# A change to a kernel

A Trainium2 kernel in raw Bass. Each change is traced through the code before it is run; then its result is given, and at the end why.

## The inputs

From the reference program:

~~~python
D_MODEL = 1024
BATCH = 1
SEQ = 256
DEPTH = 2
CHUNK = 64
EPS = 1e-6
HEAD_DIM = 64
ATTN_WIDTH = D_MODEL // 2
ATTN_HEADS = ATTN_WIDTH // HEAD_DIM
ROPE_DIM = HEAD_DIM // 4
ROPE_THETA = 500000.0
IDX_HEADS = 4
IDX_DIM = 64
IDX_SCALE = (IDX_DIM ** -0.5) * (IDX_HEADS ** -0.5)
TOPK_MAX = 256
QBLOCK = 64
CONV_WIDTH = D_MODEL // 2
CONV_GROUPS = 8
CONV_K = 3
N_BRANCH = 2
MLP_HIDDEN = 4 * D_MODEL
PROJ_SIZES = (ATTN_WIDTH, ATTN_WIDTH, ATTN_WIDTH, IDX_HEADS * IDX_DIM, IDX_DIM, IDX_HEADS,
              CONV_WIDTH, CONV_WIDTH, CONV_WIDTH, N_BRANCH * D_MODEL)
IN_COLS = sum(PROJ_SIZES)
DEPTH_2 = 1
N_HEADS_A = 8
N_KV_A = 2
GROUP_A = N_HEADS_A // N_KV_A
N_HEADS_B = 8
WINDOW = 128
WIN_BLOCK = 128
T5_BUCKETS = 32
T5_MAX_DIST = 128
GRID_W = 64
NA_ROWS = 8
NA_COLS = 16
PEER_HEADS = 8
PEER_KEYS = 128
N_EXPERTS = PEER_KEYS * PEER_KEYS
PEER_QDIM = 256
PEER_HALF = PEER_QDIM // 2
PEER_TOPK = 16
PEER_CHUNK = 128
NEG = -1e30
W_QA = N_HEADS_A * HEAD_DIM
def setup_inputs(seed=0):
    out = dict(first_inputs(seed))
    for name, value in second_inputs(seed + 1).items():
        if name != "x":
            out[name + "_2"] = value
    return out
def setup_inputs(seed=0):
    import zlib
    import numpy as np
    out = dict(_drawn_inputs(seed))
    spreads = {}
    factors = {'norm1_g_2': 4.387,
     'sink_a_2': 64.0,
     'out_norm_a_2': 58.667,
     'out_norm_b_2': 51.328,
     'final_g_2': 23.235,
     'norm2_g_2': 13.419}
    for name, (base, spread) in spreads.items():
        noise = np.random.default_rng([zlib.crc32(name.encode()), seed]).standard_normal(out[name].shape)
        drawn = base * np.exp(spread * noise) if base else spread * noise
        out[name] = __import__('jax').numpy.asarray(drawn.astype(out[name].dtype))
    for name, factor in factors.items():
        out[name] = (out[name] * factor).astype(out[name].dtype)
    return out
~~~

## The kernel

This version passes the check below. Parts that the changes do not touch are left out, as marked.

~~~python
import math
import numpy as np
from contextlib import ExitStack
import concourse.bass as bass
from concourse import mybir
F32 = mybir.dt.float32
F32R = mybir.dt.float32r
U32 = mybir.dt.uint32
ALU = mybir.AluOpType
ACT = mybir.ActivationFunctionType
AX = mybir.AxisListType
ENG = mybir.EngineType
P = 128
T, D = 256, 1024
NT, KD = T // P, D // P
LAYERS = 2
H, DH = 8, 64
W = H * DH
KW = W // P
# ... lines 20 to 29 left out
GRID_W, NA_ROWS, NA_COLS = 64, 8, 16
ROWS = T // GRID_W
PH, PK, PT = 8, 128, 16
BIAS_W = T + P
T5_W = BIAS_W + P
NA_DR = 2 * ROWS - 1
ROOT_GUESS = float(0x5F3759DF)
BIG = 1e30
OUT_OF_BLOCK = -3.0e38
TAKEN = -3.4e38
PIECE = 1024
# ... lines 41 to 46 stand in the diff
ADA_PER_LAYER = ADA_GROUPS // LAYERS
N_MIXER2 = 18 + KD
N_QUERY = 2 * PH
N_PIECES = LAYERS * N_LAYER + N_MIXER2 + N_QUERY + 2 * PK
SEL_PIECES = 8
FIRST = PH * SEL_PIECES + RING
assert KH - 4 == ADA_PER_LAYER * KD + 4 and KD % ADA_RING == 0
class Line:
    def __init__(self, eng, sem):
        self.eng, self.sem, self.n, self.seen = eng, sem, 0, {}
    def wait(self, *marks):
        for mark in marks:
            if mark is None:
                continue
            sem, value = mark
            if isinstance(value, int):
                if self.seen.get(sem.name, 0) >= value:
                    continue
                self.seen[sem.name] = value
            self.eng.wait_ge(sem, value)
    def done(self, instruction):
        instruction.then_inc(self.sem, 1)
        self.n += 1
        return self.sem, self.n
    def go(self, marks, method, *args, **kw):
        self.wait(*marks)
        return self.done(method(*args, **kw))
    def restart(self):
        self.n, self.seen = 0, {}
def build(nc, stream, x_in, gains2, gain_cols, conv_w, w_ada, b_ada, c_cols, kept_in, rope_in, na_mask_in,
          t5_in, t5_hot, rpb_pad, sinks, sub_keys, gain_out, out):
    ctx = ExitStack()
    with ctx:
        def sb(c, name, shape, dt=F32):
            return c.enter_context(nc.sbuf_tensor(name, shape, dt))
        def sem(name):
            return ctx.enter_context(nc.semaphore(name))
        t5_dram = nc.dram_tensor("t5_by_distance", [1, H * T5_W], F32, kind="Internal").ap()
        t5_rows = nc.dram_tensor("t5_rows", [P, H * T5_W], F32, kind="Internal").ap()
        rpb_rows = nc.dram_tensor("rpb_rows", [GRID_W, H * NA_DR * P], F32, kind="Internal").ap()
# ... lines 87 to 92 left out
        u_hi = sb(ctx, "u_hi", [P, KD, T], F32R)
        u_lo = sb(ctx, "u_lo", [P, KD, T], F32R)
# ... lines 95 to 98 left out
        ident, iota, iota16 = kept[:, 0:P], kept[:, P:2 * P], kept[:, 2 * P:2 * P + PT]
# ... lines 100 to 104 left out
        one, one_r = sb(ctx, "one", [P, 1]), sb(ctx, "one_r", [P, 1], F32R)
        c_col = c_col[:, :]
        bank = [ctx.enter_context(nc.psum_tensor(f"bank{i}", [P, 512], F32)) for i in range(8)]
# ... lines 108 to 113 left out
        s_kept, s_cw, s_rope, s_c = (sem(n) for n in (
            "s_kept", "s_cw", "s_rope", "s_c"))
        s_t5, s_t5w, s_t5b, s_na, s_gain2, s_sink, s_naw, s_sk = (sem(n) for n in (
# ... lines 117 to 120 left out
        s_ahi, s_alo = sem("s_ada_hi"), sem("s_ada_lo")
# ... lines 122 to 129 left out
        s_park, s_back, s_out = sem("s_park"), sem("s_back"), sem("s_out")
# ... lines 131 to 140 left out
        PE = Line(nc.tensor, sem("s_pe"))
        AC = Line(nc.scalar, sem("s_ac"))
        VE = Line(nc.vector, sem("s_ve"))
        lines = (PE, AC, VE)
        compute = bass.OrderedEngineSet([ENG.PE, ENG.Activation, ENG.DVE])
        V, S, M, G = nc.vector, nc.scalar, nc.tensor, nc.gpsimd
# ... lines 147 to 150 left out
        def split_hi(c):
            s = c % RING
            nc.scalar.wait_ge(landed[s], dyn(16) + 16 * (c // RING + 1))
            if c >= RING:
                nc.scalar.wait_ge(s_used, dyn(RING) + (c - RING + 1))
            nc.scalar.activation(w_hi[:, s, :], raw[:, s, :], ACT.Copy).then_inc(s_hi, 1)
        def split_lo(c):
            s = c % RING
            nc.vector.wait_ge(s_hi, dyn(RING) + (c + 1))
            nc.vector.tensor_tensor(w_lo[:, s, :], raw[:, s, :], w_hi[:, s, :].bitcast(F32),
                                    ALU.subtract).then_inc(s_split, 1)
        def split(c):
            split_hi(c)
            split_lo(c)
        def next_piece(last=False):
            c = at["piece"]
            at["piece"] = c + 1
            if not last:
                split(c + AHEAD)
            nc.tensor.wait_ge(s_split, dyn(RING) + (c + 1))
            return c % RING
        def used(instruction):
            instruction.then_inc(s_used, 1)
            return s_used, dyn(RING) + at["piece"]
        def mm3(o, lh, ll, rh, rl, start, stop):
# ... lines 176 to 190 stand in the diff
            n = dyn(RING) + at["piece"]
            for k in range(KD):
                PE.wait(*ready[k])
                w = slice(k * P, (k + 1) * P)
                for o, s in zip(outs, slots):
                    i = mm3(o, w_hi[:, s, w], w_lo[:, s, w], u_hi[:, k, :], u_lo[:, k, :], k == 0, k == KD - 1)
                    if k == KD - 1:
                        i.then_inc(s_used, 1)
            return (s_used, n - 1), (s_used, n)
        def piece_a(o, lhs, ks, width, first, final, banks=()):
            s = next_piece()
            for j, k in enumerate(ks):
                for tt in range(NT):
                    if j == 0 and banks:
                        take(banks[tt])
                    lh, ll = (u[:, k, tt * P:(tt + 1) * P] for u in lhs)
                    for n in range(width // 512):
                        col = j * width + n * 512
                        last = final and j == len(ks) - 1
                        i = mm3(o[tt][n], lh, ll, w_hi[:, s, col:col + 512],
                                w_lo[:, s, col:col + 512], first and j == 0, last)
                        if last and width == D:
                            bank_marks[tt][n] = PE.done(i) if tt + n < NT else None
# ... lines 214 to 221 left out
        free = {}
        def take(i):
            PE.wait(*free.get(i, ()))
        def keep_clock(b, n):
            for _ in range(n):
                M.matmul(bank[b][:, :], one_r[:, 0:1].to_broadcast([P, P]), one_r[:, 0:1].to_broadcast([P, 512]),
                         start=True, stop=True, skip_group_check=True)
        def transposes(b, sources, marks):
            take(b)
            PE.wait(*marks)
            for j, src in enumerate(sources):
                i = M.transpose(bank[b][:, j * P:(j + 1) * P], src, ident)
            return PE.done(i)
        def split_bank(src, hi, lo, mark, extra=()):
            m = AC.go((mark, *extra), S.activation, hi, src, ACT.Copy)
            return VE.go((m, mark), V.tensor_tensor, lo, src, hi.bitcast(F32), ALU.subtract), m
        def root(ss, n, m, width=1):
            v, minus_half, y, t = (ss[:, j, 0:n] for j in (1, 2, 3, 4))
            guess = ROOT_GUESS + 0.5 * math.log2(width) * 2 ** 23
            m1 = VE.go((m,), V.tensor_scalar, y.bitcast(U32), v.bitcast(U32), -0.5, guess, ALU.mult, ALU.add)
            m = VE.go((m,), V.tensor_scalar, minus_half, v, -0.5 / width, None, ALU.mult)
            VE.wait(m1)
            marks = [m] * n
            for _ in range(3):
                for i in range(n):
                    c = slice(i, i + 1)
                    marks[i] = VE.go((marks[i],), V.scalar_tensor_tensor, t[:, c], y[:, c], minus_half[:, c], y[:, c],
# ... lines 249 to 264 left out
        def add_chunk(x, tt, n, scale=None):
# ... lines 266 to 292 left out
        def added_and_turned(count, lhs, acc, x, gain, first_bank, scale=None):
            marks, turned, ready = [[None, None], [None, None]], {}, []
            turn_bank = (first_bank, 9 - first_bank, 6, 7, 0, 1, 2, 3)
            def turn(k, tt):
                if tt == 0:
                    take(turn_bank[k])
                PE.wait(marks[tt][k // 4], (s_kept, 16))
# ... lines 300 to 302 left out
            def lower(k):
                src = bank[turn_bank[k]][:, 0:T]
# ... lines 305 to 343 left out
        def attention(tt, nk, q, k, v, bias, bias_mark, buf, o, marks, pairs, sink=None):
            p, pt = buf["p"], buf["pt"]
            mx, nm, sm, ri, es = (buf["rows"][:, j, :] for j in range(5))
            for hp in range(H // 2):
                sbank = buf["score_banks"][hp]
                take(sbank)
                PE.wait(*marks)
                for e, h in enumerate(range(H)[pairs[hp]]):
                    i = M.matmul(bank[sbank][:, e * nk:(e + 1) * nk], q(h), k(h), start=True, stop=True,
                                 skip_group_check=True)
# ... lines 354 to 371 left out
            for h in range(H):
                m1 = AC.go((m,), S.activation, p[:, h, 0:nk], p[:, h, 0:nk], ACT.Exp,
                           bias=nm[:, h:h + 1], accum_out=sm[:, h:h + 1])
                if h % 3 == 2:
                    yield
            if sink is not None:
                m = VE.go((m1, e_m), V.tensor_tensor, sm, sm, es, ALU.add)
# ... lines 379 to 383 left out
            for kt in range(nk // P):
                for g in range(2):
                    b = buf["turn_banks"][n % 2]
                    t = transposes(b, [p[:, h, kt * P:(kt + 1) * P] for h in range(4 * g, 4 * g + 4)],
                                   (m1,))
                    dst = pt[:, kt, 4 * g:4 * g + 4, :]
                    src = bank[b][:, :].rearrange("p (h n) -> p h n", h=4)
                    if n % 2:
                        e1 = VE.go((t, buf.get("pt_free")), V.tensor_copy, dst, src)
                    else:
                        e1 = AC.go((t, buf.get("pt_free")), S.activation, dst, src, ACT.Copy)
                    free[b] = (e1,)
# ... lines 396 to 400 left out
            PE.wait(*buf["pt_marks"].values())
            b = buf["turn_banks"][0]
            take(b)
            for h in range(H):
                for kt in range(nk // P):
                    i = M.matmul(bank[b][:, h * DH:(h + 1) * DH], pt[:, kt, h, :], v(kt, h),
                                 start=kt == 0, stop=kt == nk // P - 1, skip_group_check=True)
            t = PE.done(i)
            buf["pt_free"] = t
            yield
            m = VE.go((t, m), V.tensor_tensor, o.rearrange("p (h d) -> p h d", h=H),
                      bank[b][:, :].rearrange("p (h d) -> p h d", h=H),
                      ri.unsqueeze(2).to_broadcast([P, H, DH]), ALU.mult)
            free[b] = (m,)
            buf["done"] = m
# ... lines 416 to 421 left out
        ph1 = ctx.enter_context(ExitStack())
# ... lines 423 to 425 left out
        buf = {"p": space[:, 0:2, :].rearrange("p a (h n) -> p (a h) n", n=T),
               "pt": space[:, 2:4, :].rearrange("p a (h n) -> p a h n", n=P),
               "rows": sb(ph1, "rows", [P, 5, H]), "score_banks": (0, 1, 2, 3), "turn_banks": (6, 7)}
        o_sb = sb(ph1, "o_sb", [P, NT, W])
        qT, kT = sb(ph1, "qT", [P, KW, T]), sb(ph1, "kT", [P, KW, T])
        v_sb = sb(ph1, "v_sb", [P, NT, W])
        gains_b = sb(ph1, "gains_b", [P, 2, D])
        gate1 = sb(ph1, "gate1", [P, D])
        gcol = sb(ph1, "gcol", [P, 2, KD])
        acol = sb(ph1, "acol", [P, 4, KD])
        st2, sst = sb(ph1, "st2", [P, 6, NT]), sb(ph1, "sst", [P, 2, 6, NT])
        ph1a = ph1.enter_context(ExitStack())
        rope_t = sb(ph1a, "rope", [P, 2, T])
        rc_rs = sb(ph1a, "rc_rs", [P, 4, T])
        RC, RS = rc_rs[:, 0, :], rc_rs[:, 1, :]
        cw_all = sb(ph1a, "cw_all", [P, LAYERS, KW * TAPS])
        cw = sb(ph1a, "cw", [P, KW, TAPS])
        gate = sb(ph1a, "gate", [P, 2 * KD, T])
        iqT, ikT = sb(ph1a, "iqT", [P, 2, T]), sb(ph1a, "ikT", [P, T])
        iw = sb(ph1a, "iw", [P, NT, IH])
        work = sb(ph1a, "work", [P, 2, T])
        score, sbias = sb(ph1a, "score", [P, NT, T]), sb(ph1a, "sbias", [P, NT, T])
        top8 = sb(ph1a, "top8", [P, 8])
        rot = sb(ph1a, "rot", [P, 2, 2 * T])
        R, R2 = sb(ph1a, "R", [P, T])[:, :], sb(ph1a, "R2", [P, T])[:, :]
        cc = sb(ph1a, "cc", [P, 2, 2 * T])
        prod = sb(ph1a, "prod", [P, KW, T + TAPS - 1])
        yc = sb(ph1a, "yc", [P, KW, T])
        o_hi, o_lo = sb(ph1a, "o_hi", [P, KW, T], F32R), sb(ph1a, "o_lo", [P, KW, T], F32R)
        y_hi, y_lo = sb(ph1a, "y_hi", [P, KW, T], F32R), sb(ph1a, "y_lo", [P, KW, T], F32R)
        relu = qT[:, 0:2, :]
        ada_raw = gate[:, :, :].rearrange("p (s a) n -> p s (a n)", s=ADA_RING)
        ada_acc = space[:, 0:ADA_PER_LAYER, :]
        ada_hi = y_hi[:, :, :].rearrange("p a n -> p (a n)")
        ada_lo = y_lo[:, :, :].rearrange("p a n -> p (a n)")
        ada_row = o_sb[0:1, :, :].rearrange("p a n -> p (a n)")
        c_act = c_tmp[:, 1, :]
        def load_first(s):
            nc.sync.dma_start(raw[:, s, :], stream[s]).then_inc(landed[s], 16)
        nc.sync.dma_start(kept[:, :], kept_in).then_inc(s_kept, 16)
        for tt in range(NT):
# ... lines 467 to 481 left out
        t5 = buf["p"][0:DH, 2, 0:H]
        t5_row = buf["p"][0:H, 3:5, :].rearrange("p a n -> p (a n)")
# ... lines 484 to 491 left out
        G.dma_start(t5_dram.rearrange("a (h n) -> (a h) n", h=H), t5_row).then_inc(s_t5w, 16)
# ... lines 493 to 495 left out
        for j in range(8):
            after_piece(20 + 2 * j)
            n = GRID_W // 8
# ... lines 499 to 514 left out
        def store_ada(g):
# ... lines 516 to 518 left out
            G.dma_start(ada_dram[g:g + 1, :], b_ada[g:g + 1, :], accum_op=ALU.add).then_inc(s_biased, 16)
# ... lines 520 to 528 left out
        x_marks = [[(s_x[tt], 16)] * 2 for tt in range(NT)]
# ... lines 530 to 532 left out
        PE.wait(ones)
# ... lines 534 to 537 left out
        for k, b in enumerate((5, 0, 1, 2, 3, 6, 7, 4)):
            i = transposes(b, [x[:, tt, k * P:(k + 1) * P] for tt in range(NT)], (*x_marks[0], *x_marks[1], (s_kept, 16)))
            m1 = AC.go((i, (s_kept, 16)), S.activation, u_hi[:, k, :], bank[b][:, 0:T], ACT.Copy,
                       scale=first_gain[:, k:k + 1])
# ... lines 542 to 547 left out
        for tt in range(NT):
            got_sums[0] = squares(x, space_junk, 5, x_marks, tt)
        for layer in range(LAYERS):
            U = (u_hi, u_lo)
            got = {}
            def main_part():
# ... lines 554 to 576 left out
                for tt in range(NT):
                    mv = AC.go((m, got["rm"]), S.activation, v_sb[:, tt, :], bank[tt][:, :], ACT.Copy,
                               scale=rm[:, 0, tt:tt + 1])
# ... lines 580 to 602 left out
                for f in (0, 2):
# ... lines 604 to 617 left out
                    dst = yc[:, f:f + 2, :].rearrange("p a n -> p (a n)")
# ... lines 619 to 622 left out
                def sigmoid_part(f, m):
                    got["gate"] = AC.go((m,), S.activation, gate[:, f:f + 2, :], gate[:, f:f + 2, :], ACT.Tanh,
                                        scale=0.5)
# ... lines 626 to 649 left out
            def rope(d, r, names, cos, sin):
                slot, name = names
                VE.wait((s_rope, 16), got.get("R"))
# ... lines 653 to 667 left out
            def side_part():
# ... lines 669 to 673 left out
                diag = score[:, 0, :].rearrange("p (t n) -> p t n", t=NT)
# ... lines 675 to 681 left out
                PE.wait(m)
# ... lines 683 to 687 left out
                VE.wait((s_rope, 16))
                VE.go((m,), V.tensor_tensor, RC, R, rope_t[:, 0, :], ALU.mult)
                VE.go((m,), V.tensor_tensor, RS, R, rope_t[:, 1, :], ALU.mult)
                got["R"] = VE.go((m,), V.tensor_tensor, R2, R, R, ALU.mult)
# ... lines 692 to 694 left out
                PE.wait(got["ik", 0])
# ... lines 696 to 708 left out
                for tt in range(NT):
                    nk = (tt + 1) * P
                    PE.wait(got["iq", 0, "r"], got["ik", 0, "r"])
                    b = (2, 3)
                    for h in range(IH):
# ... lines 714 to 717 left out
                        i = M.matmul(bank[bb][:, (h // 2) * nk:(h // 2 + 1) * nk],
                                     iqT[r0:r0 + DH, h // 2, tt * P:(tt + 1) * P],
                                     ikT[r0:r0 + DH, 0:nk], start=True, stop=True,
                                     skip_group_check=True)
# ... lines 722 to 734 left out
                    src = sc
                    for r in range(TOPK // 8):
                        m = VE.go((m,), V.max, top8[:, :], src)
                        dst = work[:, r % 2, 0:nk]
                        m = VE.go((m,), V.match_replace, dst, top8[:, :], src, TAKEN)
                        src = dst
# ... lines 741 to 746 left out
                    if tt == layer == 0:
# ... lines 748 to 750 left out
                        S.activation(t5_row, bank[7][0:H, :], ACT.Copy).then_inc(s_t5c, 1)
# ... lines 752 to 763 left out
                VE.wait((s_t5w, 16))
                ready = [got[n, f, "r"] for n in "qk" for f in (0, 2)] + [got["v"]]
# ... lines 766 to 786 left out
            PE.wait(*got["o"], *got["y"])
            merged, u_marks = [], []
            def split_merged(g):
                src = cc[:, g % 2, :].rearrange("p (a n) -> p a n", a=2)
                hi, lo = u_hi[:, 2 * g:2 * g + 2, :], u_lo[:, 2 * g:2 * g + 2, :]
# ... lines 792 to 806 left out
                m = VE.go((ma, got["gate"], got.get(("cc", e))), V.scalar_tensor_tensor, cc[:, e, :],
                          g0, 1.0, bank[pb][:, :], ALU.add, ALU.mult)
# ... lines 809 to 819 left out
            for k in range(KD - held):
                PE.wait(*u_marks[k // 2])
                piece_a(acc, U, (k,), D, k == 0, False)
            PE.wait(*u_marks[-1], *u_marks[-2])
# ... lines 824 to 826 left out
            def up(q, tile, first=False, own=None):
                hi, lo = own or (a_hi[:, q, :], a_lo[:, q, :])
# ... lines 829 to 843 left out
                nc.vector.tensor_copy(hi, relu[:, q, :]).then_inc(s_act, 1)
                nc.vector.wait_ge(s_act, tile * 3 + 2)
                nc.vector.tensor_tensor(lo, relu[:, q, :], hi.bitcast(F32), ALU.subtract).then_inc(s_act, 1)
# ... lines 847 to 855 left out
            def ada_piece(g, k):
# ... lines 857 to 864 left out
                else:
                    nc.vector.wait_ge(s_ada, n)
                    nc.vector.scalar_tensor_tensor(total, ada_raw[:, k % ADA_RING, :], c_act[:, k:k + 1], total,
                                                   ALU.mult, ALU.add).then_inc(s_ada, 1)
            def ada_split(g):
# ... lines 870 to 872 left out
                nc.scalar.activation(ada_hi, total, ACT.Copy).then_inc(s_ahi, 1)
                nc.vector.wait_ge(s_ahi, n + 1)
                nc.vector.tensor_tensor(ada_lo, total, ada_hi.bitcast(F32), ALU.subtract).then_inc(s_alo, 1)
            def ada_sum(g):
# ... lines 877 to 879 left out
                for half in range(2):
                    cols = slice(half * 512, (half + 1) * 512)
                    M.matmul(bank[6 + half][:, :], ones, ada_hi[:, cols], start=True, stop=False,
                             skip_group_check=True)
                    i = M.matmul(bank[6 + half][:, :], ones, ada_lo[:, cols], start=False, stop=True,
                                 skip_group_check=True)
# ... lines 886 to 888 left out
                for half in range(2):
                    i = nc.scalar.activation(ada_row[:, half * 512:(half + 1) * 512], bank[6 + half][0:1, :],
                                             ACT.Copy)
# ... lines 892 to 903 left out
            take(6), take(7)
# ... lines 905 to 921 left out
            for q in range(2):
                up(q, tile0 + KH - 2 + q, own=(o_hi[:, q, :], o_lo[:, q, :]))
# ... lines 924 to 927 left out
            for b in (4, 5):
                free[b] = ((s_act, (layer + 1) * KH * 3),)
            for b in (6, 7):
                free[b] = ((s_row, (layer + 1) * ADA_PER_LAYER),)
            last_tiles = [(a_hi, a_lo, 1), (o_hi, o_lo, 0), (o_hi, o_lo, 1)]
            if layer < LAYERS - 1:
                last_tiles.pop(0)
            last_downs = (len(last_tiles), lambda j, tt: [a[:, last_tiles[j][2], tt * P:(tt + 1) * P] for a in last_tiles[j][0:2]],
                          acc)
            nc.scalar.wait_ge(s_free, (layer + 1) * ADA_PER_LAYER + 1)
            if layer < LAYERS - 1:
                u_ready, x_sums = added_and_turned(*last_downs, x, gains[:, layer + 1, :], 5, mlp_scale)
                got_sums[0] = squares(x, space_junk, 5, x_sums, 1)
                assert at["piece"] == (layer + 1) * N_LAYER
        ph1a.close()
# ... lines 943 to 949 stand in the diff
        rows2 = sb(ph1b, "rows2", [P, 5, H])
        kaT, vaT = sb(ph1b, "kaT", [P, T]), sb(ph1b, "vaT", [P, T])
        va = sb(ph1b, "va", [P, NT, P])
# ... lines 953 to 958 stand in the diff
        G.dma_start(gcol[:, :, :], gain_cols).then_inc(s_gain2, 16)
        row = H * NA_DR * P
        def load_bias_b(half, h):
            G.dma_start(
                bias_b[half * GRID_W:(half + 1) * GRID_W, h, :].rearrange("p (q c) -> p q c", c=GRID_W),
                bass.AP(tensor=rpb_rows.tensor, offset=(h * NA_DR + 1 - half) * P + GRID_W - 1,
                        ap=[[row - 1, GRID_W], [P, BIAS_W // GRID_W], [1, GRID_W]])).then_inc(s_na, 16)
        def load_column(j, g, done):
            G.dma_start(acol[:, j, :], ada_dram[g:g + 1, :].rearrange("a (k p) -> p (a k)", p=P),
                        allow_slow_non_contiguous=True).then_inc(done, 16)
# ... lines 969 to 971 left out
        for n in range(ADA_PER_LAYER * KD):
            load_ada(LAYERS - 1, n)
            if n == 6:
                G.dma_start(na_mask[:, :], na_mask_in).then_inc(s_na, 16)
                G.dma_start(sink[:, :], sinks.partition_broadcast(P)).then_inc(s_sink, 16)
            if n >= 8:
                load_bias_b((n - 8) // H, (n - 8) % H)
            if n == KD + 3:
                G.dma_start(bias_a[:, :, :], bass.AP(tensor=t5_rows.tensor, offset=P - 1,
                                                     ap=[[H * T5_W - 1, P], [T5_W, H], [1, BIAS_W]])
# ... lines 982 to 992 left out
        ada_norm1, ada_rest = (s_ada1, 16 * 2), (s_ada2, 16 * 3)
        got = {}
        def column_scale(j, side):
            return VE.go((side, (s_gain2, 32)), V.scalar_tensor_tensor, acol[:, 2 * j + 1, :],
                         acol[:, 2 * j + 1, :], 1.0, gcol[:, j, :], ALU.add, ALU.mult)
        diag = space[:, 3, 0:NT * P].rearrange("p (t n) -> p t n", t=NT)
        def diagonals(r):
# ... lines 1000 to 1005 stand in the diff
            def lower_tile(k, m, m1):
                ready.append((m1, VE.go((m, m1), V.tensor_tensor, u_lo[:, k, :], hT[:, k % 4, :],
                                        u_hi[:, k, :].bitcast(F32), ALU.subtract)))
            turned = []
            place = [(6, 0), (7, 0), (0, 0), (1, 0), (2, 0), (2, T), (3, 0), (3, T)]
            for k, (b, col) in enumerate(place):
                if col == 0:
                    take(b)
                for tt in range(NT):
                    PE.wait(got["diag", tt], *marks[tt])
                    i = M.matmul(bank[b][:, col + tt * P:col + (tt + 1) * P], src[:, tt, k * P:(k + 1) * P],
                                 diag[:, tt, :], start=True, stop=True, skip_group_check=True)
                turned.append(PE.done(i))
            for k, (b, col) in enumerate(place):
                i = turned[k] if k < 4 else turned[k // 2 * 2 + 1]
                old = ready[k - 4] if k >= 4 else ()
                tile = bank[b][:, col:col + T]
                if k % 2 == on_act:
                    m = AC.go((i, scaled, *old, *marks_b), S.activation, hT[:, k % 4, :], tile,
                              ACT.Identity, bias=acol[:, 2 * j, k:k + 1], scale=acol[:, 2 * j + 1, k:k + 1])
                else:
                    m = VE.go((i, *old, *marks_b), V.tensor_scalar, hT[:, k % 4, :], tile,
                              acol[:, 2 * j + 1, k:k + 1], acol[:, 2 * j, k:k + 1], ALU.mult, ALU.add)
                m1 = AC.go((m,), S.activation, u_hi[:, k, :], hT[:, k % 4, :], ACT.Copy)
                if k >= 4 and col == 0:
                    marks_b.append(m)
                else:
                    free[b] = (m, *marks_b)
                    marks_b.clear()
                late.append((k, m, m1))
                if len(late) > 1:
                    lower_tile(*late.pop(0))
            lower_tile(*late.pop(0))
            return ready
        space_lo = [space[:, 0, 0:512], space[:, 2, 0:512]]
        scaled = column_scale(0, ada_norm1)
        x_marks, g_marks = [[None, None], [None, None]], [[None, None], [None, None]]
        def sum_of(tt, n):
            cols = slice(n * 512, (n + 1) * 512)
            x_marks[tt][n] = add_chunk(x, tt, n, mlp_scale)
            g_marks[tt][n] = VE.go((x_marks[tt][n], (s_gain2, 32)), V.tensor_tensor, xn[:, tt, cols],
                                   x[:, tt, cols], gains_b[:, 0, cols], ALU.mult)
        def sums():
            for tt in range(NT):
                for n in range(2):
                    sum_of(tt, n)
                    square_of(x, 5, x_marks, tt, n)
# ... lines 1053 to 1055 left out
        def square_of(src, row, marks, tt, n):
            cols = slice(n * 512, (n + 1) * 512)
            junk_mark[0] = AC.go((marks[tt][n], junk_mark[0]), S.activation, space_lo[0], src[:, tt, cols], ACT.Square,
                                 accum_out=st[:, row + n, tt:tt + 1])
            return junk_mark[0]
        splits = held_pieces(*last_downs, sums())
        take(5)
# ... lines 1063 to 1065 left out
        VE.wait(m, junk_mark[0])
        m1 = VE.go((m,), V.tensor_tensor, st[:, 0, :], st[:, 5, :], st[:, 6, :], ALU.add)
        m = VE.go((m,), V.tensor_tensor, st[:, 9, :], st[:, 7, :], st[:, 8, :], ALU.add)
        m1 = VE.go((m1,), V.tensor_scalar, st2[:, 1, :], st[:, 0, :], 1.0 / D, EPS, ALU.mult, ALU.add)
# ... lines 1070 to 1078 left out
        U = (u_hi, u_lo)
# ... lines 1080 to 1085 left out
            got["bias_b"] = VE.go(((s_na, 16 * (1 + 2 * H)),), V.tensor_tensor, bb, bb,
                                  na_mask[:, :].unsqueeze(1).to_broadcast([P, 2 * c, GRID_W]), ALU.add)
# ... lines 1088 to 1090 left out
        def unit(tt, kind, q, k, v, bias, bias_mark, o, ready, order, turn_banks, out_bank, limit=None):
# ... lines 1092 to 1094 left out
            for hp, heads in enumerate(order):
                sbank = own["score_banks"][hp % 2]
                take(sbank)
                PE.wait(*(got[name] for name in ready[hp]))
                for e, h in enumerate(range(H)[heads]):
                    i = M.matmul(bank[sbank][:, e * T:(e + 1) * T], q(h), k(h), start=True, stop=True,
                                 skip_group_check=True)
# ... lines 1102 to 1128 left out
            marks = []
            for kt in range(NT):
                for g in range(2):
                    b = turn_banks[g]
                    i = transposes(b, [p[:, h, kt * P:(kt + 1) * P] for h in range(4 * g, 4 * g + 4)], (m1,))
                    dst = pt[:, kt, 4 * g:4 * g + 4, :]
                    src = bank[b][:, :].rearrange("p (h n) -> p h n", h=4)
# ... lines 1136 to 1145 left out
            PE.wait(*marks, got[("vat", "vb")[kind]])
# ... lines 1147 to 1191 left out
        def turned_va():
            take(7)
            PE.wait(got["va"])
# ... lines 1195 to 1243 left out
        def branch_scales(kind, tiles):
            marks = [got["squares", kind, tt] for tt in range(NT)[tiles]]
# ... lines 1246 to 1284 left out
        for tt in range(NT):
            PE.wait(*got["mixed", 0, tt])
# ... lines 1287 to 1308 left out
        split_hi(c + KW - 1)
        next(b1)
        split_lo(c + KW - 1)
        scaled = column_scale(1, ada_rest)
        branch_scales(1, slice(1, 2))
        next(b1)
        PE.wait(*got["mixed", 1, 0])
        for j in range(KW):
            M.wait_ge(s_split, dyn(RING) + (c + j + 1))
            i = out_part(slot[j], KW + j, 0, 0)
        got["out", 0, 0] = PE.done(i)
        add_out(0, 0)
        for j in range(KW):
            if j == KW // 2:
                run(b1)
                square_of(x, 5, x_marks, 0, 0)
            i = out_part(slot[j], KW + j, 0, 1)
# ... lines 1326 to 1331 stand in the diff
                i = out_part(slot[j], KW + j, 1, n)
            i.then_inc(s_used, 1)
# ... lines 1334 to 1339 stand in the diff
                if n:
                    i.then_inc(s_used, 1)
            got["out", 1, n] = (s_used, dyn(RING) + (c + KW)) if n else PE.done(i)
# ... lines 1343 to 1357 stand in the diff
        GROUP = 4
# ... lines 1359 to 1366 stand in the diff
            assert at_tail[0] <= PK * T
            return Z[:, at_tail[0] - n:at_tail[0]]
        scores = tail(PH * 4 * PK).rearrange("p (h n) -> p h n", h=PH)
        hs, hs2, cand, cand2, eq = tail(512), tail(512), tail(512), tail(512), tail(512)
        val = tail(64).rearrange("p (a n) -> p a n", a=4)
        idx = tail(64).rearrange("p (a n) -> p a n", a=4)
        idxf = tail(64).rearrange("p (t s n) -> p t s n", t=2, s=2)
        pick = tail(64).rearrange("p (a n) -> p a n", a=2)
        pick_hl, pick_f = tail(64), tail(64)
# ... lines 1376 to 1394 stand in the diff
                                 qhT[:, 2 * h + side, tt * P:(tt + 1) * P], skT[:, 2 * h + side, :],
                                 start=True, stop=True, skip_group_check=True)
# ... lines 1397 to 1416 stand in the diff
        S.sem_inc(s_z, 2)
        def expert_up(q, tile, exponentials=()):
            nc.tensor.wait_ge(s_z, tile + 1)
            m = piece_b([bank[4 + q][:, 0:T]], *U)
            run(exponentials)
            nc.scalar.wait_ge(*m)
            nc.scalar.activation(Z[:, bass.ds(tile * T, T)], bank[4 + q][:, 0:T],
                                 ACT.Gelu_apprx_tanh).then_inc(s_z, 1)
        def top16(rows_of, m):
            m0 = [m] * len(rows_of)
            for r in range(2):
                half = slice(8 * r, 8 * r + 8)
                if r:
                    for a, (src, spare, v, ix) in enumerate(rows_of):
                        m0[a] = CH.go((m0[a],), V.match_replace, spare, v[:, 0:8], src, TAKEN)
                for a, (src, spare, v, ix) in enumerate(rows_of):
                    m0[a] = CH.go((m0[a],), V.max, v[:, half], spare if r else src)
                for a, (src, spare, v, ix) in enumerate(rows_of):
                    m = CH.go((m0[a],), V.max_index, ix[:, half], v[:, half], spare if r else src)
                yield
            got["chain"] = m
        def select(h):
            m = CH.go((), V.tensor_copy, hs, scores[:, bass.ds(h, 1), :].rearrange("p a n -> p (a n)"))
            for a2 in (0, 2):
                yield from top16([(hs[:, a * PK:(a + 1) * PK], hs2[:, a * PK:(a + 1) * PK],
# ... lines 1442 to 1446 left out
            for tt in range(NT):
                m = CH.go((m,), V.tensor_tensor,
                          cand[:, tt * 256:(tt + 1) * 256].rearrange("p (i j) -> p i j", j=PT),
                          v4[:, tt, 0, :].unsqueeze(2).to_broadcast([P, PT, PT]),
                          v4[:, tt, 1, :].unsqueeze(1).to_broadcast([P, PT, PT]), ALU.add)
# ... lines 1452 to 1468 left out
            ms = [CH.go((m,), V.tensor_tensor, e5[side][:, tt],
                        pick_f[:, 32 * side + PT * tt:32 * side + PT * (tt + 1)].unsqueeze(2).to_broadcast(
                            [P, PT, PT]),
                        iota16.unsqueeze(1).to_broadcast([P, PT, PT]), ALU.is_equal)
# ... lines 1473 to 1483 left out
        with nc.Fori(0, PH, engines=compute) as h:
# ... lines 1485 to 1501 left out
        def weigh():
# ... lines 1503 to 1509 left out
            PE.wait(m)
# ... lines 1511 to 1524 left out
        AC.wait(scores_read)
# ... lines 1526 to 1528 left out
        AC.wait(got["sel"])
        VE.wait(got["sel"])
# ... lines 1531 to 1549 left out
        def maps(g):
            q = g % 2
            M.wait_ge(s_eq, 2 * g + 2)
            M.wait_ge(s_hs, g + 1)
            if g >= 2:
                M.wait_ge(s_m, g - 1)
                M.wait_ge(s_kept_g, g - 1)
# ... lines 1557 to 1562 left out
        def keep(g, n):
            S.wait_ge(s_g, g + 1)
            S.activation(by_tile[:, n:PK, tokens(g)], map_of(g, slice(n, PK)), ACT.Copy).then_inc(s_kept_g, 1)
# ... lines 1566 to 1571 left out
        def up_into_maps(step, tile, kept_groups, new):
            q, cut = tile % 2, T - GROUP * kept_groups
            M.wait_ge(s_z, tile + 1)
# ... lines 1575 to 1596 left out
        for step in range(steps):
            tile, ready = FIRST + step, mapped
# ... lines 1599 to 1620 left out
        M.wait_ge(s_z, PK + 1)
# ... lines 1622 to 1626 left out
        V.wait_ge(s_z, PK + 2)
# ... lines 1628 to 1630 left out
        def weighted(q, tile, read, hi=a_hi, lo=a_lo):
# ... lines 1632 to 1634 left out
            S.activation(hi[:, q, :], zj, ACT.Copy).then_inc(s_ah, 1)
            V.wait_ge(s_ah, tile + 1)
            V.tensor_tensor(lo[:, q, :], zj, hi[:, q, :].bitcast(F32), ALU.subtract).then_inc(s_al, 1)
        def expert_down(q, tile, first=False, last=False):
            weighted(1 - q, tile + 1, dyn(RING) + at["piece"])
            s = next_piece()
            M.wait_ge(s_al, tile + 1)
# ... lines 1642 to 1659 left out
        S.wait_ge(s_used, N_PIECES - PK // 2)
        S.wait_ge(s_al, PK // 2)
# ... lines 1662 to 1671 left out
        VE.wait((s_back, 48))
        marks, done = [[None, None], [None, None]], {}
# ... lines 1674 to 1687 left out
        def last_parts(j, tt):
            M.wait_ge(s_al, PK - 2 + j)
# ... lines 1690 to 1693 left out
        for tt in range(NT):
            for n in range(2):
                cols = slice(n * 512, (n + 1) * 512)
                if n:
                    m1 = AC.go((m, marks[tt][n]), S.activation, yo[:, tt, cols], yo[:, tt, cols], ACT.Copy,
                               scale=st[:, 3, tt:tt + 1])
# ... lines 1700 to 1714 left out
def interleaved(up, down):
    order = [up[0], up[1]]
# ... lines 1717 to 1719 left out
def weight_stream(a):
    parts = []
    cuts = np.cumsum([W, W, W, IH * DH, DH, IH, W, W, W, 2 * D])
    for l in range(LAYERS):
# ... lines 1724 to 1727 left out
        pair = np.stack([pieces_b4(a["w_attn_out"][l]), pieces_b4(a["w_conv_out"][l])], 1)
# ... lines 1729 to 1741 left out
def kept_table(gains):
    row = np.arange(P, dtype=np.float32)
# ... lines 1744 to 1812 left out
~~~

## The check

Each version is built for the chip and then run in the instruction-level simulator with its race detector on. The run must end, and the outputs must be finite and agree with the reference within bounds. A version can fail by a data race, a semaphore race, a deadlock, NaN or inf, wrong values, a read of memory that it has not written, or a refusal by the build. The simulator fills memory that was never written with NaN and refuses most reads of bytes that still belong to an earlier tile.

## Change 1, to the kernel above

~~~diff
--- before.py
+++ after.py
@@ -41,6 +41,7 @@
 RING = 4
 AHEAD = 3
 U_SHIFT, U_REST = 56, 8
+U_WIDE = T + 16
 N_LAYER = 59 + 2 * KH
 ADA_GROUPS = 6
 ADA_RING = 4
@@ -176,15 +177,16 @@
             M.matmul(o, lh, rh, start=start, stop=False, skip_group_check=True)
             M.matmul(o, lh, rl, start=False, stop=False, skip_group_check=True)
             return M.matmul(o, ll, rh, start=False, stop=stop, skip_group_check=True)
-        def piece_b(o, rhs_hi, rhs_lo, kt=KD, parts=1, last=False, ready=None):
+        def piece_b(o, rhs_hi, rhs_lo, kt=KD, parts=1, last=False, ready=None, order=None):
             s = next_piece(last)
+            order = order or tuple(range(kt))
             for part in range(parts):
-                for k in range(kt):
+                for k in order:
                     if ready is not None:
                         PE.wait(*ready[k])
                     col = (part * kt + k) * P
                     i = mm3(o[part], w_hi[:, s, col:col + P], w_lo[:, s, col:col + P],
-                            rhs_hi[:, k, :], rhs_lo[:, k, :], k == 0, k == kt - 1)
+                            rhs_hi[:, k, :], rhs_lo[:, k, :], k == order[0], k == order[-1])
             return used(i)
         def two_pieces(outs, ready):
             slots = [next_piece(), next_piece()]
@@ -943,7 +945,6 @@
         ph1b = ph1.enter_context(ExitStack())
         mx_hi, mx_lo = sb(ph1b, "mx_hi", [P, KD, T], F32R), sb(ph1b, "mx_lo", [P, KD, T], F32R)
         p2 = sb(ph1b, "p2", [P, H, T])
-        bias_a, bias_b = sb(ph1b, "bias_a", [P, H, BIAS_W]), sb(ph1b, "bias_b", [P, H, BIAS_W])
         na_mask = sb(ph1b, "na_mask", [P, GRID_W])
         sink = sb(ph1b, "sink", [P, H])
         ob_sb = sb(ph1b, "ob_sb", [P, NT, W])
@@ -953,6 +954,9 @@
         qbT = sb(ph1b, "qbT", [P, KW, T])
         hT = sb(ph1b, "hT", [P, 4, T])
         og, junk = sb(ph1b, "og", [P, 2, W]), sb(ph1b, "junk", [P, 2, W])
+        token_row, side_sum = sb(ph1b, "token_row", [P, T]), sb(ph1b, "side_sum", [P, 3 * KD])
+        ph1c = ph1b.enter_context(ExitStack())
+        bias_a, bias_b = sb(ph1c, "bias_a", [P, H, BIAS_W]), sb(ph1c, "bias_b", [P, H, BIAS_W])
         G.wait_ge(s_naw, 16 * 8)
         G.wait_ge(s_t5r, 16 * 8)
         start_ada(LAYERS - 1)
@@ -1000,6 +1004,44 @@
             for tt in range(NT):
                 m = VE.go((r, (s_kept, 16)), V.tensor_scalar, diag[:, tt, :], ident, st[:, 3, tt:tt + 1], None, ALU.mult)
                 got["diag", tt] = m
+        def turn_place(k):
+            return 4 + k // 2, (k % 2) * T
+        def turn_tile(k, tt, marks, turned):
+            b, col = turn_place(k)
+            if tt == 0 and k % 2 == 0:
+                take(b)
+            PE.wait(marks[tt][k // 4], (s_kept, 16))
+            i = M.transpose(bank[b][:, col + tt * P:col + (tt + 1) * P], x[:, tt, k * P:(k + 1) * P], ident)
+            if tt == NT - 1:
+                turned[k] = PE.done(i)
+        def shift_columns(hi, lo, j, scaled):
+            src = acol[:, 2 * j, :].unsqueeze(2).to_broadcast([P, KD, 2])
+            m1 = AC.go((scaled,), S.activation, hi[:, :, T:T + 2], src, ACT.Copy)
+            return m1, VE.go((m1, scaled), V.tensor_tensor, lo[:, :, T:T + 2], src, hi[:, :, T:T + 2].bitcast(F32),
+                             ALU.subtract)
+        LOWER_ORDER = (0, 2, 1, 3, 4, 6, 5, 7)
+        def lower_scaled(k, hi, lo, j, scaled, turned):
+            b, col = turn_place(k)
+            src, gain, t = bank[b][:, col:col + T], acol[:, 2 * j + 1, k:k + 1], turned[k | 1]
+            m1 = AC.go((t, scaled, *(free[b] if k % 2 else ())), S.activation, hi[:, k, 0:T], src, ACT.Copy, scale=gain)
+            m = VE.go((m1, t, scaled), V.scalar_tensor_tensor, lo[:, k, 0:T], src, gain, hi[:, k, 0:T].bitcast(F32),
+                      ALU.mult, ALU.subtract)
+            free[b] = (m1, m)
+            return m1, m
+        def roots_as_row(b):
+            take(b)
+            PE.wait(got["diag", 0], got["diag", 1])
+            for tt in range(NT):
+                i = M.matmul(bank[b][:, tt * P:(tt + 1) * P], one[:, 0:1].to_broadcast([P, P]), diag[:, tt, :],
+                             start=True, stop=True, skip_group_check=True)
+            m = AC.go((PE.done(i),), S.activation, token_row[:, :], bank[b][:, 0:T], ACT.Copy)
+            free[b] = (m,)
+            return m
+        def rooted_and_shifted(b, dst, n, done, row):
+            m1 = AC.go((done,), S.activation, side_sum[:, n:n + 1], bank[b][:, T:T + 1], ACT.Copy)
+            m = VE.go((done, row, m1), V.tensor_tensor, dst, bank[b][:, 0:T], token_row[:, :], ALU.mult)
+            free[b] = (m, m1)
+            return AC.go((m, m1), S.activation, dst, dst, ACT.Identity, bias=side_sum[:, n:n + 1])
         def modulated_to_u(src, marks, scaled, j, on_act):
             ready, late, marks_b = [], [], []
             VE.wait(scaled)
@@ -1326,6 +1368,10 @@
         got["out", 0, 1] = PE.done(i)
         add_out(0, 1)
         square_of(x, 5, x_marks, 0, 1)
+        ph1c.close()
+        raw2 = [sb(ph1c, name, [P, KD, U_WIDE], F32R) for name in ("raw_u_hi", "raw_u_lo")]
+        shifts2 = shift_columns(*raw2, 1, scaled)
+        turned2 = {}
         PE.wait(*got["mixed", 1, 1])
         for j in range(KW // 2):
             for n in range(2):
@@ -1334,6 +1380,8 @@
         at["piece"] = c + KW
         split_hi(c + KW)
         split_lo(c + KW)
+        for k in range(KD):
+            turn_tile(k, 0, x_marks, turned2)
         for n in range(2):
             for j in range(KW // 2, KW):
                 i = out_part(slot[j], KW + j, 1, n)
@@ -1343,15 +1391,15 @@
             if not n:
                 split_hi(c + KW + 1)
             add_out(1, n)
+        for k in range(KD):
+            turn_tile(k, 1, x_marks, turned2)
+        raw_ready = {k: lower_scaled(k, *raw2, 1, scaled, turned2) for k in LOWER_ORDER}
+        split_lo(c + KW + 1)
+        split(c + KW + 2)
+        for n in range(2):
             square_of(x, 5, x_marks, 1, n)
-        take(5)
-        keep_clock(5, 20)
         diagonals(token_roots(junk_mark[0]))
-        split_lo(c + KW + 1)
         S.dma_start(x_dram.rearrange("t p d -> p t d"), x[:, :, :]).then_inc(s_park, 16)
-        split_hi(c + KW + 2)
-        h2_ready = modulated_to_u(x, x_marks, scaled, 1, 1)
-        split_lo(c + KW + 2)
         ph1.close()
         Z = sb(ctx, "Z", [P, PK * T])
         sel = sb(ctx, "sel", [P, 3, T])
@@ -1359,8 +1407,8 @@
         rows_a = sb(ctx, "rows_a", [P, 2, GROUP, P])
         fresh = sb(ctx, "fresh", [P, 2, T])
         rows_b = [a[:, :, :].rearrange("p a (e n) -> p (a e) n", n=P) for a in (a_hi, a_lo)]
-        qhT = Z[:, 0:N_QUERY * T].rearrange("p (f t) -> p f t", t=T)
-        skT = Z[:, N_QUERY * T:N_QUERY * (T + PK)].rearrange("p (f n) -> p f n", n=PK)
+        qhT = Z[:, 2 * N_QUERY * T:3 * N_QUERY * T].rearrange("p (f t) -> p f t", t=T)
+        skT = Z[:, 3 * N_QUERY * T:N_QUERY * (3 * T + PK)].rearrange("p (f n) -> p f n", n=PK)
         at_tail = [PH * SEL_PIECES * T]
         def tail(n):
             at_tail[0] += n
@@ -1376,19 +1424,29 @@
         best = tail(NT * P).rearrange("p (t n) -> p t n", t=NT)
         rowcol = tail(2 * NT * P).rearrange("p (s t n) -> p s t n", s=2, t=NT)
         smx = tail(2 * NT * PH).rearrange("p (a n) -> p a n", a=2)
-        AC.wait((s_park, 16))
-        VE.wait((s_park, 16))
-        take(4), take(5)
-        pair = two_pieces([bank[4][:, 0:T], bank[5][:, 0:T]], h2_ready)
-        for f in range(2):
-            m = AC.go((pair[f],), S.activation, qhT[:, f, :], bank[4 + f][:, 0:T], ACT.Copy)
-            free[4 + f] = (m,)
-        S.dma_start(skT, sub_keys).then_inc(s_sk, 16)
-        q_there = [m]
+        RAW2 = tuple(a[:, :, 0:T + 2] for a in raw2)
+        N_RAW = 10
+        U = (u_hi, u_lo)
+        q_there, h2_ready = {}, {}
+        def raw_query(f, b):
+            take(b)
+            return piece_b([bank[b][:, 0:T + 2]], *RAW2, ready=raw_ready if f == 0 else None,
+                           order=LOWER_ORDER if f == 0 else None)
+        def query_fixed(f, b, m):
+            q_there[f] = rooted_and_shifted(b, qhT[:, f, :], f, m, row)
+        def tile_fixed(k):
+            b, col = turn_place(k)
+            src, h = bank[b][:, col:col + T], hT[:, k % 4, :]
+            m = VE.go((row, turned2[k | 1]), V.scalar_tensor_tensor, h, src, acol[:, 3, k:k + 1], token_row[:, :],
+                      ALU.mult, ALU.mult)
+            free[b] = (m,)
+            m1 = AC.go((m,), S.activation, u_hi[:, k, :], h, ACT.Identity, bias=acol[:, 2, k:k + 1])
+            h2_ready[k] = (m1, VE.go((m, m1), V.scalar_tensor_tensor, u_lo[:, k, :], h, acol[:, 2, k:k + 1],
+                                     u_hi[:, k, :].bitcast(F32), ALU.add, ALU.subtract))
         def key_scores(h):
             b = h % 4
             take(b)
-            PE.wait(q_there[h], (s_sk, 16))
+            PE.wait(q_there[2 * h + 1], (s_sk, 16))
             for tt in range(NT):
                 for side in range(2):
                     i = M.matmul(bank[b][:, (2 * tt + side) * PK:(2 * tt + side + 1) * PK],
@@ -1397,20 +1455,57 @@
             m = VE.go((PE.done(i),), V.tensor_copy, scores[:, h, :], bank[b][:, :])
             free[b] = (m,)
             return m
-        for f in range(2, N_QUERY, 2):
-            b = 4 + (f // 2) % 2 if f > 2 else 6
+        PE.wait(*shifts2)
+        m = raw_query(0, 0)
+        side_mark = AC.go((m,), S.activation, side_sum[:, 0:1], bank[0][:, T:T + 1], ACT.Copy)
+        first_there = AC.go((m,), S.activation, qhT[:, 0, :], bank[0][:, 0:T], ACT.Copy)
+        free[0] = (first_there,)
+        S.dma_start(skT, sub_keys).then_inc(s_sk, 16)
+        asked = {f: raw_query(f, f) for f in (1, 2)}
+        row = roots_as_row(3)
+        asked[3] = raw_query(3, 0)
+        m = VE.go((first_there, row), V.tensor_tensor, qhT[:, 0, :], qhT[:, 0, :], token_row[:, :], ALU.mult)
+        q_there[0] = AC.go((m, side_mark), S.activation, qhT[:, 0, :], qhT[:, 0, :], ACT.Identity,
+                           bias=side_sum[:, 0:1])
+        query_fixed(1, 1, asked[1])
+        asked[4] = raw_query(4, 3)
+        query_fixed(2, 2, asked[2])
+        query_fixed(3, 0, asked[3])
+        asked[5] = raw_query(5, 1)
+        query_fixed(4, 3, asked[4])
+        query_fixed(5, 1, asked[5])
+        asked[6] = raw_query(6, 2)
+        tile_fixed(0)
+        query_fixed(6, 2, asked[6])
+        asked[7] = raw_query(7, 3)
+        tile_fixed(1)
+        query_fixed(7, 3, asked[7])
+        key_scores(0)
+        asked[8] = raw_query(8, 2)
+        tile_fixed(2)
+        tile_fixed(3)
+        query_fixed(8, 2, asked[8])
+        key_scores(1)
+        asked[9] = raw_query(9, 3)
+        tile_fixed(4)
+        tile_fixed(5)
+        query_fixed(9, 3, asked[9])
+        tile_fixed(6)
+        tile_fixed(7)
+        for f in range(N_RAW, N_QUERY, 2):
+            b = 4 + (f // 2) % 2
             take(b)
-            piece_b([bank[b][:, 0:T]], *U)
+            piece_b([bank[b][:, 0:T]], *U, ready=h2_ready if f == N_RAW else None)
             m = piece_b([bank[b][:, T:2 * T]], *U)
             m = AC.go((m,), S.activation, qhT[:, f:f + 2, :].rearrange("p a n -> p (a n)"),
                       bank[b][:, :], ACT.Copy)
             free[b] = (m,)
-            q_there.append(m)
-            if 2 < f < N_QUERY - 2:
-                key_scores(f // 2 - 2)
-        key_scores(PH - 3)
-        key_scores(PH - 2)
-        m = key_scores(PH - 1)
+            q_there[f + 1] = m
+            key_scores(f // 2 - 3)
+        for h in range(PH - 3, PH):
+            m = key_scores(h)
+        AC.wait((s_park, 16))
+        VE.wait((s_park, 16))
         take(4), take(5)
         VE.wait(m)
         CH = Line(nc.vector, s_chain)
~~~

### Trace

1. The diff, hunk by hunk.
- `U_WIDE = T + 16` = 272, the column count of the new raw tiles.
- `piece_b` gains `order`, which sets the k sequence and the start/stop flags.
- `bias_a` and `bias_b` leave their place after `p2`. They go to the end of `ph1b`, in a new stack `ph1c`, behind the new `token_row` (1024 B) and `side_sum` (96 B).
- New helpers turn x in banks 4 to 7, lower it unnormalised, and build a root row and per-query fixes.
- `ph1c.close()`, then `raw2` is placed over the bias bytes. Turns are mixed with the output pieces, and the `take(5)`/`keep_clock` and `modulated_to_u` calls go.
- `qhT` moves to Z floats 8192 to 12287, `skT` to 12288 to 14335. The `s_park` waits move later.
- Queries 0 to 9 become raw queries in banks 0 to 3, 10 to 15 use banks 4 and 5, and key scores use h % 4.

2. `order`: the default is `tuple(range(kt))`, so start is k = 0 and stop is kt-1, as before. With `LOWER_ORDER`, start is 0 and stop is 7, and all eight k occur once. This closes.

3. Turn banks. k = 0,1 use bank 4, 2,3 use 5, 4,5 use 6 and 6,7 use 7. `lower_scaled` waits on `turned[k | 1]`, the last transpose into that bank. For k = 1 the scalar read also waits on `free[4]`, which holds the vector read of k = 0. Thus the two engines do not meet in one bank. `tile_fixed` reads come later on the vector engine, and query 10 takes bank 5 after `tile_fixed(3)`. Closed by those marks.

4. Raw queries. Bank 0: query 0, freed by `first_there`; query 3, freed by `query_fixed(3, 0, ...)`; then `key_scores(0)`. Bank 3: the root row, then queries 4, 7, 9, then `key_scores(3)`. Each has a `take`. `key_scores(0)` waits on `q_there[1]`, a later scalar count than `q_there[0]`. The tail calls heads 2, 3, 4 for f = 10, 12, 14 and then 5, 6, 7. Their marks 5, 7, 9, 11, 13, 15 all exist. Piece count: 10 + 6 = 16, as before.

5. Algebra. Columns 0 to 255 hold gain times x; columns 256 and 257 hold the shift. After the matmul, `token_row` multiplies and `side_sum` adds. That equals the query of the modulated row. hT reuse: tile 4 rewrites hT slot 0, but the vector `u_lo` operation of tile 0 waited on the scalar reader `m1`, and that of tile 1 waited on `m`, tile 1's own vector write of hT, which comes after tile 0's `u_lo` operation. No fault here.

6. The moved allocation. Question: what did the bytes of `bias_a` and `bias_b` hold before, and what do they hold now? `ph1a.close()` is followed by `ph1b`, so both start at the same address, called 0. The phase-a tensors, in bytes per partition:
- rope 0 to 2048, rc_rs to 6144, cw_all (96) and cw (48) to 6288.
- gate, 16*256*4, to 22672; this is `ada_raw`.
- iqT and ikT to 25744, iw to 25776, work to 27824, score and sbias to 31920, top8 to 31952.
- rot to 36048, R and R2 to 38096, cc to 42192, prod (4*258*4 = 4128) to 46320, yc to 50416.
- o_hi and o_lo 50416 to 58608, y_hi 58608 to 62704, y_lo 62704 to 66800.

7. Phase b before the change: mx_hi and mx_lo to 16384, p2 to 24576, bias_a 24576 to 36864, bias_b 36864 to 49152. Both lay above gate and below o_hi. Only work, score, rot, cc, prod, part of yc and similar tensors, dead by the time the bias DMAs run, were under them.

8. Phase b after the change: p2 ends at 24576, na_mask 24832, sink 24864, ob_sb 28960, rows2 29120, kaT/vaT/va 32192, qbT 36288, hT 40384, og and junk 48576, token_row 49600, side_sum 49696. Then bias_a is 49696 to 61984 and bias_b 61984 to 74272. So bias_a covers all of o_hi and o_lo and most of y_hi; bias_b covers the end of y_hi and all of y_lo. Small padding cannot undo overlaps of thousands of bytes.

9. Are those phase-a tensors still live when the bias DMAs run? The GpSimd queue issues them inside `for n in range(ADA_PER_LAYER * KD)`, beside `load_ada(LAYERS - 1, n)`, n = 0 to 23. `ADA_PER_LAYER` = 3 and `KD` = 8 give three groups of eight. Text position after `ph1a.close()` orders nothing, since this queue runs beside the last layer's MLP and feeds its ada pieces.
- n = 8: `load_bias_b(0, 0)` writes 61984 to 63520 in partitions 0 to 63. n = 9, 10 and so on write the following 1536-byte heads.
- n = 11 (`KD + 3`): the `bias_a` DMA writes 49696 to 61984.
- Groups 1 and 2 are consumed only after their loads n = 8 to 15 and 16 to 23. `ada_split(g)` for them then does `nc.scalar.activation(ada_hi, total, ACT.Copy)` and the vector subtract into `ada_lo`. These are y_hi and y_lo, 58608 to 66800.
- `up(q, ..., own=(o_hi[:, q, :], o_lo[:, q, :]))` writes o_hi and o_lo near the end of the layer. `last_tiles` includes them, so `held_pieces(*last_downs, sums())` reads them after that.

10. Could a wait order them? `load_ada`'s body is left out. Even so, it precedes the consumption of its own ring slot, so it can wait at most for older ring users. The load at n = 11 cannot wait for `ada_split` of group 1, which needs pieces 12 to 15, loaded later on the same queue. Nor does a printed line make `ada_split` or `up` wait on `s_na` or the bias_a completion; the first printed `s_na` wait is the later one for `got["bias_b"]`. The Trainium skill's DMA page gives the completion semaphore as the ordering available. The load at n = 8, too, can wait only for older ring users and not for `ada_split` of group 0, so DMA writes of bias and engine writes of `ada_hi` and `ada_lo` hit the same bytes unordered.

11. Remaining places. `raw2` (17408 B) fits within the 24576 B bias area. x, `space` and the other lines before `rows` are left out, so the exact overlap of Z with `acol` and `hT` cannot be formed. Growth of phase b is about 1 KiB.

12. Weighing. The banks, query algebra and piece counts hold. The moved bias tables do not: they now lie on o_hi, o_lo, y_hi and y_lo while the last MLP layer still uses these. On any schedule accesses to `y_hi` and `y_lo` are unordered. They would also spoil the bias tables or the ada sums, but the race detector meets the conflict before the outputs are compared. The forecast is a data race in SBUF between the GpSimd-queue bias loads and the scalar/vector writes.

Verdict before the run: it fails with a data race (chance of passing: 5 in 100).

### Result

The version failed with a data race.

~~~text
RaceCondition: Single-core race (core 0)
WRITE(y_hi) without proper synchronization with prior op WRITE(bias_b) that updates s_na to 32, but this WRITE only waited on s_na >= 16. The prior op is SDMA packets on SWDGE queue 0 (qPoolDynamic) engines 0,1,2,3,4,5,6,7,8,9,10,11,12,13,14,15 (#66 on engine 0).
Prior Instruction I-7682 :  PL DMACopy out=[dt.float32@bias_b_set:[[3072, 64], [64, 6], [1, 64]]] in=[dt.float32@rpb_rows_set+191:[[7167, 64], [128, 6], [1, 64]]] queue=qPoolDynamic mode=Copy oob_is_err=True cce_op=AluOpType.bypass single_packet=False ant_dge_precooked=False  update:S[s_na]+=16
Current Instruction I-7316 : ACT Activation out=[dt.float32r@y_hi_set:[[1024, 128], [1, 1024]]] in=[dt.float32@space_set:R[Activation_tmp_7314][[4096, 128], [1, 1024]], 0, 1, 0] func=ActivationFunctionType.Copy  update:S[s_ada_hi]++1
~~~

## Trying a fix

Steps 8 to 10 found this fault: the write of y_hi is `ada_split`'s `ada_hi` copy, and the write of bias_b, taking s_na to 32, is `load_bias_b`. The tables must return behind `p2`, in a stack that still closes before `raw2`.

~~~diff
--- before.py
+++ after.py
@@ -946,4 +946,6 @@
         mx_hi, mx_lo = sb(ph1b, "mx_hi", [P, KD, T], F32R), sb(ph1b, "mx_lo", [P, KD, T], F32R)
         p2 = sb(ph1b, "p2", [P, H, T])
+        ph1c = ph1b = ph1b.enter_context(ExitStack())
+        bias_a, bias_b = sb(ph1c, "bias_a", [P, H, BIAS_W]), sb(ph1c, "bias_b", [P, H, BIAS_W])
         na_mask = sb(ph1b, "na_mask", [P, GRID_W])
         sink = sb(ph1b, "sink", [P, H])
@@ -956,6 +958,4 @@
         og, junk = sb(ph1b, "og", [P, 2, W]), sb(ph1b, "junk", [P, 2, W])
         token_row, side_sum = sb(ph1b, "token_row", [P, T]), sb(ph1b, "side_sum", [P, 3 * KD])
-        ph1c = ph1b.enter_context(ExitStack())
-        bias_a, bias_b = sb(ph1c, "bias_a", [P, H, BIAS_W]), sb(ph1c, "bias_b", [P, H, BIAS_W])
         G.wait_ge(s_naw, 16 * 8)
         G.wait_ge(s_t5r, 16 * 8)
~~~

The tables return to bytes 24576 to 49152, below `o_hi` at 50416; `na_mask` and `sink` also regain their old places. Closing the nested stack puts `raw2` at 24576 to 41984, so it misses the tensors still used above the tables. The total is unchanged. The risks are overlaps with `Z` or `sel`, whose base rests on left-out lines, and a fault in the new turns or queries that the first race hid. The layout looks sound, so passing is more likely than not. Chance of passing: 68 in 100.

The patched version passed the check.

The run confirms that the old places of the tables clear the race and that no second fault shows in the check; the patched version was not run on a chip. The patch cures the fault by separating the bytes, with no wait added. It gives up nothing of the change: `raw2` still lies on the tables' bytes, while `hT`, `token_row` and `side_sum` lie higher. The rebound `ph1b` puts these three into the stack that `ph1c.close()` closes, although they are used afterwards. Until `ph1.close()` their bytes stay untouched by a new tensor only because `raw2` alone is allocated in between and ends below them. No run tested the query hunks alone, so they are not proven singly.

## Why change 1 failed

The deciding rule is the one in the Trainium skill's DMA page: a DMA's full completion count tells that its data has landed. A wait satisfied by an earlier load on the same semaphore orders nothing of the next one.

Before the change the addresses protected these lines, not a wait. The tables lay between `gate` and `o_hi`, over scratch such as `cc` and `prod`, which is dead by the time the bias DMAs run.

A chip would be harmed too: either the ada operand or the bias table can be overwritten (not run).

The trace in hindsight. The forecast was right, by the real cause. Steps 6 to 10 decided it, and the runs bear out the overlap of `bias_b` with `y_hi`.

Step 10 rested partly on the left-out body of `load_ada`; the result settles that no wait there orders `load_bias_b(0, 0)` against this `ada_hi` write. The printed message does not give the ada group, and the overlaps with `o_hi`, `o_lo` and `y_lo` are not named by it. Step 6 took `TAPS` as 3 from `CONV_K`, its own definition being left out. The patched version keeps the query and bank code of steps 2 to 5. Step 11 left the overlap of `Z` open; the check found no fault there in the patched layout.

To carry over. When a tensor moves within a stack that reuses a closed stack's bytes, lay out both stacks in bytes and check every early DMA into the new place against what the older phase still writes or reads there.
